# A change to a kernel

A Trainium2 kernel in raw Bass. Each change is traced through the code before it is run; then its result is given, and at the end why.

## The inputs

From the reference program:

~~~python
D_MODEL = 1024
BATCH = 1
SEQ = 512
DEPTH = 2
N_MEM = 256
N_MIXERS = 2
N_A = (DEPTH + 1) // 2
N_B = DEPTH // 2
MIX_WIDTH = D_MODEL
MEM_HEADS = 4
MEM_HEAD_DIM = MIX_WIDTH // 4 // MEM_HEADS
MEM_WIDTH = MEM_HEADS * MEM_HEAD_DIM
MIXER_WIDTH = MIX_WIDTH - MEM_WIDTH
GLA_HEADS = 4
GLA_DV = MIXER_WIDTH // GLA_HEADS
GLA_DK = GLA_DV // 2
GLA_HK = GLA_HEADS * GLA_DK
GLA_GATE_RANK = 16
GLA_GATE_TAU = 16.0
GLA_CHUNK = 64
GLA_IN = 2 * GLA_HK + MIXER_WIDTH + GLA_GATE_RANK + MEM_WIDTH + MIX_WIDTH
DIL_GROUPS = ((128, 1), (512, 4), (2048, 16))
DIL_HEADS = 6
DIL_HEAD_DIM = MIXER_WIDTH // DIL_HEADS
DIL_IN = len(DIL_GROUPS) * 3 * MIXER_WIDTH + MEM_WIDTH + MIX_WIDTH
ROPE_THETA = 500000.0
ROPE_DIM = DIL_HEAD_DIM // 4
NORM_EPS = 1e-6
GRID_W = 64
CTX_LEN = 256
MIX_WIDTH_2 = D_MODEL
NA_HEADS = 6
NA_HEAD_DIM = 64
NA_WIDTH = NA_HEADS * NA_HEAD_DIM
NA_WIN_H = 8
NA_WIN_W = 16
NA_QBLOCK = 16
NA_STRIP = NA_QBLOCK + NA_WIN_W
DIFF_HEADS = 4
DIFF_QK_DIM = 48
def setup_inputs(seed=0):
    out = dict(first_inputs(seed))
    for name, value in second_inputs(seed + 1).items():
        if name != "x":
            out[name + "_2"] = value
    return out
def setup_inputs(seed=0):
    import zlib
    import numpy as np
    out = dict(_drawn_inputs(seed))
    spreads = {}
    factors = {'mem_norm_w': 8.0,
     'norm_w': 2.84,
     'b_gate': 2.716,
     'gla_norm_w': 5.555,
     'na_rpb_2': 8.0,
     'diff_lk2_2': 8.0,
     'conv_b_2': 6.689,
     'conv_ln_b_2': 8.0}
    for name, (base, spread) in spreads.items():
        noise = np.random.default_rng([zlib.crc32(name.encode()), seed]).standard_normal(out[name].shape)
        drawn = base * np.exp(spread * noise) if base else spread * noise
        out[name] = __import__('jax').numpy.asarray(drawn.astype(out[name].dtype))
    for name, factor in factors.items():
        out[name] = (out[name] * factor).astype(out[name].dtype)
    return out
~~~

## The kernel

This version passes the check below. Parts that the changes do not touch are left out, as marked.

~~~python
# ... lines 1 to 4 stand in the diff
from concourse import mybir
ALU = mybir.AluOpType
ACT = mybir.ActivationFunctionType
F32 = mybir.dt.float32
I32 = mybir.dt.int32
F32R = mybir.dt.float32r
AX_X = mybir.AxisListType.X
P = 128
D = 1024
KT = D // P
T = 512
TT = T // P
NMEM = 256
CT = NMEM // P
EPS = 1e-6
BANK = 512
BANKS = 8
WCOLS = 512
WSLOTS = 3
WNARROW = 384
# ... lines 25 to 30 stand in the diff
GRANK = 16
GTAU = 16.0
BH, BD = 6, 128
BG = 3
DIL = 4
NH, ND = 6, 64
# ... lines 37 to 39 left out
DH, DD, DV = 4, 48, 96
# ... lines 41 to 46 left out
C_NK, C_NV, C_DK, C_DV, C_NQ, C_NG, C_DQ, C_DG, C_CA, C_CB, C_CG = (
# ... lines 48 to 55 stand in the diff
BIAS_OFF = (0, -8, -16)
# ... lines 57 to 88 left out
    for kind, block in enumerate((0, 1, 3)):
# ... lines 90 to 95 left out
def schedule():
    s = []
    add = lambda readers, *key: s.append((key, readers))
# ... lines 99 to 138 left out
    add("vv", "mPV", "A")
    add("", "wide", "wout", "A", 1)
# ... lines 141 to 147 stand in the diff
    for g in range(2):
        add("aav", "Bproj", 0, g)
# ... lines 150 to 186 stand in the diff
        both = l == 0
# ... lines 188 to 215 left out
        parts = [("av", "dF", l, "v", g) for g in range(3)] + [("av", "dF", l, "k", g) for g in range(3)]
# ... lines 217 to 249 left out
        items = diff_items(l)
# ... lines 251 to 280 left out
        for t in (TT, TT + 1, 0, 1, 2, 3) if both else range(TT):
            add("vv", "yo", l, t)
            if both and t == 0:
                add("vvvv", "hcT", 1)
    out, n, split = [], 0, 0
# ... lines 286 to 303 stand in the diff
def split_jobs(key):
    if key[0] in ("nq", "nvF", "Bproj") or key == ("nk", 0) or key == ("nkc", 1):
# ... lines 306 to 315 left out
    if key[0] in ("nq", "nvF", "gate", "dF") and n == 2 * groups:
# ... lines 317 to 320 left out
def hybrid_stack_kernel(nc, ins, consts, out):
    steps = schedule()
    base, readers, order_of = {}, [], {}
    for n, (key, who) in enumerate(steps):
        base[key] = len(readers)
        order_of[key] = n
# ... lines 327 to 336 left out
    with ExitStack() as ctx:
        def sb(name, shape, dt=F32):
            return ctx.enter_context(nc.sbuf_tensor(name, shape, dt))
        def sem(name):
            return ctx.enter_context(nc.semaphore(name))
        def dram(name, shape):
            return nc.dram_tensor(name, shape, F32, kind="Internal").ap()
        arena_cols = 29696
        with (nc.sbuf_tensor("arena", [P, arena_cols], F32) as arena, nc.sbuf_tensor("hT", [P, KT, T], F32) as hT,
              nc.sbuf_tensor("wring", [P, WSLOTS, KT * WCOLS], F32) as wring,
              nc.sbuf_tensor("branch", [P, KT, T], F32) as branch):
            pass
        arena_r = sb("arena_r", [P, arena_cols], F32R)
# ... lines 350 to 352 left out
        def at(off, *dims, parts=P):
            n = math.prod(dims)
            v = arena[0:parts, off:off + n]
            if len(dims) == 1:
                return v
            names = "abcde"[:len(dims)]
            sizes = {c: d for c, d in zip(names[1:], dims[1:])}
            return v.rearrange(f"p ({' '.join(names)}) -> p {' '.join(names)}", **sizes)
        ident = sb("ident", [P, P])
        vec = sb("vec", [P, V_ROWS + 2 * CW_ROWS])
        modv = sb("modv", [P, 2, 2, KT, 2])
        dil_mask = sb("dil_mask", [P, 3 * P])
        na_mask = sb("na_mask", [P, 3, GRID_H * STRIP])
        diff_rope = sb("diff_rope", [P, 2, TT, DD])
# ... lines 367 to 373 stand in the diff
            v = stat[:, cols[0]:cols[0] + n]
            cols[0] += n
            if len(dims) == 1:
                return v
            names = "abcde"[:len(dims)]
# ... lines 379 to 386 stand in the diff
        x = at(0, TT, D)
# ... lines 388 to 395 stand in the diff
        memraw = at(14720, CT, D)
        memn = at(18816, CT, D)
# ... lines 398 to 413 left out
        gdec = sb("gdec", [GK, GH, T // GCHUNK])
        mprob = at(6144, 8, 2, NMEM)
# ... lines 416 to 421 stand in the diff
        bo12 = at(26112, T)
# ... lines 423 to 485 left out
        psum_full = sem("psum_full")
        evac = {"a": sem("evac_scalar"), "v": sem("evac_vector")}
        w_full = [sem(f"w_full{i}") for i in range(WSLOTS)]
        vecs_in, vecs2_in, gla_in, const_in, mem_in, x_in = (sem(n) for n in (
            "vecs_in", "vecs2_in", "gla_in", "const_in", "mem_in", "x_in"))
        dve_chain, act_chain, pool_chain = sem("dve_chain"), sem("act_chain"), sem("pool_chain")
        silu_c, sq_done, rstd_ready, xn_ready = (sem(n) for n in ("silu_c", "sq_done", "rstd_ready", "xn_ready"))
        av_rounded, av_rest0, av_rest1 = sem("av_rounded"), sem("av_rest0"), sem("av_rest1")
        wide_hi, wide_lo_even, wide_lo_odd, out_hi, out_lo = (sem(n) for n in (
# ... lines 495 to 504 stand in the diff
        fw_in, xc_in, x_final, x_saved, x_back, pads_zero, lam_in, lam_dots, lam_exps, lam_ready = (sem(n) for n in (
            "fw_in", "xc_in", "x_final", "x_saved", "x_back", "pads_zero", "lam_in", "lam_dots", "lam_exps",
            "lam_ready"))
        rpb_saved, ebias_saved, bias_ready = (sem(n) for n in ("rpb_saved", "ebias_saved", "bias_ready"))
        bias_in = [sem("bias_in_even"), sem("bias_in_odd")]
        nv_saved, strips_in, na_negmax, na_probs, ctx_negmax, ctx_probs = (sem(n) for n in (
            "nv_saved", "strips_in", "na_negmax", "na_probs", "ctx_negmax", "ctx_probs"))
        diff_staged, diff_negmax, diff_w, o_sq, o_rstd, o_normed = (sem(n) for n in (
            "diff_staged", "diff_negmax", "diff_w", "o_sq", "o_rstd", "o_normed"))
        conv_done, ln_var, ln_rstd, ln_done = (sem(n) for n in ("conv_done", "ln_var", "ln_rstd", "ln_done"))
        gmul_in, y_sq, y_rstd, x_new, out_saved = (sem(n) for n in ("gmul_in", "y_sq", "y_rstd", "x_new", "out_saved"))
        def bank(key, i):
            return banks[(base[key] + i) % BANKS]
        def claim(pe, key, i):
            n = base[key] + i
            if n >= BANKS:
                pe.wait_ge(evac[readers[n - BANKS]], ordinal[n - BANKS])
            return bank(key, i)
        def full(eng, key, i):
            eng.wait_ge(psum_full, base[key] + i + 1)
            return bank(key, i)
        def read_by_pe(eng, key):
            eng.wait_ge(psum_full, base[key] + njobs[key])
        def evacuated(eng, key, i=-1):
            n = base[key] + i % njobs[key]
            eng.wait_ge(evac[readers[n]], ordinal[n])
        def cols_of(w, c0, n):
            return w.rearrange("(k p) c -> p k c", p=P)[:, :, c0:c0 + n]
        wa, wb, wout, wmem = ins["w_in_a"][0], ins["w_in_b"][0], ins["w_out"], ins["w_memkv"]
        chunks = [(("memkv", l), cols_of(wmem[l], 0, 512), 512, ("memkv", l)) for l in range(2)]
        chunks += [
# ... lines 536 to 541 left out
            (("qm", "A"), cols_of(wa, A_M, 256), 256, ("qm", "A")),
            (("gate", "A", 2), cols_of(wa, A_GATE + 768, 256), 256, ("gate", "A", 7)),
# ... lines 544 to 561 stand in the diff
            for name, c0, n, last in (
# ... lines 563 to 570 left out
        chunk_at = {name: n for n, (name, *_) in enumerate(chunks)}
        def chunk(pe, name):
            n = chunk_at[name]
            pe.wait_ge(w_full[n % WSLOTS], loaded(n))
            return slot(n)
        def loads(n):
            return 3 if chunks[n][0][0] == "Bproj" else 1
        def slot(n):
            c = chunks[n][2]
            return wring[:, n % WSLOTS, 0:KT * c].rearrange("p (k c) -> p k c", c=c)
        def loaded(n):
            return 16 * sum(loads(m) for m in range(n % WSLOTS, n + 1, WSLOTS))
# ... lines 583 to 590 stand in the diff
        before_mem = split_at[("Bproj", 1, 0), 0]
        split_starts = [("wout", "A"), ("wout", "B"), ("yo", 0, TT - 1)]
        split_bounds = [sum(split_jobs(key) for key, _ in steps[:order_of[start]]) for start in split_starts]
        def split_place(n):
# ... lines 595 to 600 stand in the diff
            third = sum(range(WSLOTS)) - sum(wide)
# ... lines 602 to 607 stand in the diff
            at_ = chunk_at["Av", min(i, 1)]
            c, k = chunks[at_][2], ((0, KT), (0, KT - 1), (KT - 1, KT))[i]
            rest = wring_r[:, at_ % WSLOTS, 0:KT * c].rearrange("p (k c) -> p k c", c=c)
            return at_, slot(at_)[:, k[0]:k[1]], av_hi[i], rest[:, k[0]:k[1]]
        def av_pair(half, k):
            i = 0 if half == 0 else 1 + k // (KT - 1)
            j = k - (KT - 1) * (i == 2)
            _, _, hi, rest = av_parts(i)
# ... lines 616 to 629 left out
        def last_use(n):
            key, g = split_list[n]
            if key == ("nk", 0) or key == ("nkc", 1):
                key = ("nkc", 0) if key[1] == 0 else ("nk", 1)
            last = max(i for i, (group, _) in enumerate(split_banks(key, njobs[key])) if group == g)
            return base[key] + last + 1
        def split_weights(n):
# ... lines 637 to 648 left out
            at_, u = chunk_at[name], split_place(n)
            m = GK if kind == "Aproj" else P
# ... lines 651 to 659 stand in the diff
        def split_place_free(eng, n):
            if n < UNITS:
                read_by_pe(eng, ("memkv", 1) if n == 0 else ("Aglow",))
                return
            for start, bound in zip(split_starts, split_bounds):
                if bound <= n < bound + UNITS:
                    if start[0] == "yo" and n < bound + 3:
# ... lines 667 to 675 stand in the diff
        norms = {}
        for ph, src, dst, nt in (("m", memraw, memn, CT), ("A", x, xn, TT), ("B", x, xn, TT), ("c0", xc, cxcn, CT),
# ... lines 678 to 686 left out
        d_max, d_neg, d_s, d_rec = (stats(4, 4) for _ in range(4))
        o_ss, o_rs = stats(TT + CT, DH), stats(TT + CT, DH)
# ... lines 689 to 697 stand in the diff
                for t in range(norms[ph][2]):
# ... lines 699 to 702 left out
        for ph in norms:
# ... lines 704 to 743 left out
        PT_TILES = (1, 2, 3, 4, 5, 6, 7, 8, 9, 10, 11, 12, 13, 14, 15)
# ... lines 745 to 751 stand in the diff
            for n in range(len(chunks)):
                name = chunks[n][0]
# ... lines 754 to 766 stand in the diff
                    n = 3 * l + kind
                    items.append((order_of[("BS", n - 1) if n else ("Bproj", 0, 0)], "ebias", (l, kind)))
# ... lines 769 to 777 left out
        def _(sp):
            def late_vectors():
                n_vec = 0
                def piece(r, c, src):
                    sp.dma_start(vrows2[r - V_EARLY:r - V_EARLY + src.shape[0], c:c + src.shape[1]], src).then_inc(vecs2_in, 16)
                    return 1
# ... lines 784 to 788 left out
                for l in range(2):
                    sw = ins["diff_subln_g_2"][l:l + 1]
                    for r in range(3):
                        f = r * P
                        while f < (r + 1) * P:
                            e = f % DV
                            n = min(DV - e, (r + 1) * P - f)
                            n_vec += piece(V_SUB + 3 * l + r, f - r * P, sw[:, e:e + n])
# ... lines 797 to 802 stand in the diff
                    sp.dma_start(lam_v[:, :, q, :], ins[name].partition_broadcast(P)).then_inc(lam_in, 16)
                sp.dma_start(wgu, ins["w_gate_up"][0]).then_inc(gla_in, 16)
# ... lines 805 to 811 left out
            sp.dma_start(memraw, ins["mem"][0].rearrange("(t p) d -> p t d", p=P)).then_inc(mem_in, 16)
            sp.wait_ge(vecs_in, VECS_IN)
            for _, what, arg in sync_items():
                if what == "chunk":
                    name, src, c, last = chunks[arg]
                    if arg >= WSLOTS:
# ... lines 818 to 829 stand in the diff
                    if arg == 0:
# ... lines 831 to 836 stand in the diff
                    for qq in range(16):
# ... lines 838 to 876 left out
                elif what == "x_again":
                    read_by_pe(sp, ("gate", "A", 7))
                    sp.dma_start(x, ins["x"][0].rearrange("(t p) d -> p t d", p=P)).then_inc(x_in, 16)
                elif what == "x0_back":
                    read_by_pe(sp, ("Bproj", BH - 1, BG - 1))
                    sp.wait_ge(x0_saved, 16 * TT)
                    sp.dma_start(x, x0_dram.rearrange("(t p) d -> p t d", p=P)).then_inc(x0_back, 16)
                elif what == "x_back":
                    l, last_q = arg
# ... lines 886 to 888 left out
                elif what == "gmul":
                    l, last_pv = arg
                    read_by_pe(sp, last_pv)
                    if l == 0:
                        read_by_pe(sp, ("dF", 0, "q", 2))
                        sp.dma_start(xc, ins["ctx_2"][0].rearrange("(t p) d -> p t d", p=P)).then_inc(xc_back, 16)
                    sp.wait_ge(gate_saved, 32 * (l + 1))
                    for c in range(2):
                        sp.dma_start(gmul[:, c], gate_dram[l, c].partition_broadcast(P)).then_inc(gmul_in, 16)
# ... lines 898 to 902 left out
        def _(pool):
            count = {"chain": 0}
            def chained(ins):
                count["chain"] += 1
                ins.then_inc(pool_chain, 1)
                pool.wait_ge(pool_chain, count["chain"])
# ... lines 909 to 920 left out
            for l in range(2):
                pool.dma_start(rpb_dram[l][0:RPB_PAD].rearrange("(a n) -> a n", a=1),
                               zeros[:, 0:RPB_PAD]).then_inc(rpb_saved, 16)
# ... lines 924 to 934 stand in the diff
                for t in range(norms[ph][2]):
                    norm_roots(ph, t)
            for key, _ in steps:
                kind = key[0]
                if kind == "modT":
                    l = key[1]
                    pool.wait_ge(gate_row, l + 1)
# ... lines 942 to 950 stand in the diff
                    evacuated(pool, key, 1)
# ... lines 952 to 954 left out
                    nc.gpsimd.tensor_tensor(gkin[:, b], gk[:, h], gt[:, b, 1], ALU.mult).then_inc(gla_keys, 1)
                    nc.gpsimd.tensor_tensor(gkout[:, b], gk[:, h], gt[:, b, 3], ALU.mult).then_inc(gla_keys, 1)
                elif kind == "split":
                    _, w, hi, rest = split_weights(key[1])
                    pool.wait_ge(split_hi, key[1] + 1)
                    nc.gpsimd.tensor_tensor(rest, w, hi.bitcast(F32), ALU.subtract).then_inc(split_lo, 1)
                elif key == ("Aw", 0):
                    _, w, hi, rest = av_parts(0)
                    pool.wait_ge(av_rounded, 1)
                    nc.gpsimd.tensor_tensor(rest, w, hi.bitcast(F32), ALU.subtract).then_inc(av_rest0, 1)
                elif kind == "wide":
                    for q in (0, 2):
# ... lines 967 to 975 stand in the diff
                        pool.wait_ge(gla_sq, 2 * h + i + 1)
# ... lines 977 to 1036 left out
        def _(act):
            count = {"chain": 0}
            def chained(ins):
                count["chain"] += 1
                ins.then_inc(act_chain, 1)
                act.wait_ge(act_chain, count["chain"])
            def free(ins):
                ins.then_inc(evac["a"], 1)
# ... lines 1045 to 1058 left out
            for key, _ in steps:
# ... lines 1060 to 1082 left out
                elif kind == "wide":
# ... lines 1084 to 1090 left out
                    for q in range(4):
                        at_, w, hi, _ = wide_parts(name, l, n, q)
                        if q == 0:
                            act.wait_ge(w_full[at_ % WSLOTS], loaded(at_))
                        move(hi, w).then_inc(wide_hi, 1)
                elif kind == "outs":
# ... lines 1097 to 1101 left out
                    elif l == "A":
                        read_by_pe(act, ("gate", "A", 7))
# ... lines 1104 to 1110 stand in the diff
                            evacuated(act, ("doT", l, st), k - 3)
# ... lines 1112 to 1164 left out
                elif kind == "Ao":
                    h = key[1]
                    for i in range(2):
# ... lines 1168 to 1176 left out
                            ins_ = move(go[:, t, h * GV:(h + 1) * GV], b[:, j * GV:(j + 1) * GV], gla_rs[:, h, t:t + 1])
# ... lines 1178 to 1184 stand in the diff
                    free(move(qmem[key[1]][:, 0], full(act, key, 0)[:, :]))
                elif kind == "mS":
                    ph = "AB".index(key[1])
                    for i in range(8):
                        b = bank(key, i)
                        act.wait_ge(mem_negmax, 8 * ph + i + 1)
# ... lines 1191 to 1375 left out
        def _(dve):
            count = {"chain": 0}
            taps = {"lat": 0, "ctx": 0}
            def chained(ins_):
                count["chain"] += 1
                ins_.then_inc(dve_chain, 1)
                dve.wait_ge(dve_chain, count["chain"])
            def free(ins_):
                return ins_.then_inc(evac["v"], 1)
            def mul(out, a, b):
                return nc.vector.tensor_tensor(out, a, b, ALU.mult)
            def scaled(out, a, s):
                return nc.vector.tensor_scalar(out, a, s, None, ALU.mult)
# ... lines 1389 to 1431 left out
            for key, _ in steps:
# ... lines 1433 to 1438 left out
                elif kind == "vecT":
# ... lines 1440 to 1454 left out
                    for l in range(2):
                        chained(nc.vector.tensor_tensor(lam[:, l:l + 1], lam_st[:, l, 1:2], lam_st[:, l, 0:1], ALU.subtract))
# ... lines 1457 to 1494 stand in the diff
                        c = V_MEM + 2 * i
                        scaled(memT[:, 2 * i], b[:, 0:NMEM], vec[:, c:c + 1])
                        free(scaled(memT[:, 2 * i + 1], b[:, NMEM:], vec[:, c + 1:c + 2]))
                elif kind == "wide":
                    for q in (1, 3):
                        _, w, hi, rest = wide_parts(*key[1:], q)
# ... lines 1501 to 1503 left out
                elif kind == "outs":
                    name, l, st, rows = key[1:]
                    hi, lo = out_parts[st]
# ... lines 1507 to 1510 left out
                elif key == ("Aw", 1):
                    for i in (1, 2):
                        _, w, hi, rest = av_parts(i)
# ... lines 1514 to 1543 left out
                elif kind == "Aproj":
# ... lines 1545 to 1559 left out
                    last = by_chunk(t3)[:, :, GCHUNK - 1:GCHUNK].to_broadcast([GK, T // GCHUNK, GCHUNK])
                    nc.vector.tensor_tensor(by_chunk(t4), last, by_chunk(t3), ALU.subtract).then_inc(gla_cum, 1)
# ... lines 1562 to 1564 left out
                    mul(gq[:, h], gq[:, h], t1).then_inc(gla_qin, 1)
# ... lines 1566 to 1572 stand in the diff
                                                   full(dve, key, 0)[:, :].rearrange("p (t q) -> p t q", q=P)))
# ... lines 1574 to 1592 left out
                elif kind == "mS":
                    ph = "AB".index(key[1])
                    def mem_normalise(i):
                        evacuated(dve, key, i)
                        chained(nc.vector.reciprocal(m_rec[:, ph, i], m_sum[:, ph, i]))
                        mul(mprob[:, i], mprob[:, i],
                            m_rec[:, ph, i].unsqueeze(2).to_broadcast([P, 2, NMEM])).then_inc(mem_probs, 1)
                    for i in range(8):
                        b = full(dve, key, i)
                        chained(nc.vector.reduce_max(m_max[:, ph, i], b[:, :].rearrange("p (h m) -> p h m", h=2), AX_X))
                        scaled(m_neg[:, ph, i], m_max[:, ph, i], -mem_scale).then_inc(mem_negmax, 1)
# ... lines 1604 to 1606 left out
                elif kind == "mT":
# ... lines 1608 to 1613 stand in the diff
                        free(mul(branch[:, 6 + j], full(dve, key, j)[:, :], branch[:, 6 + j]))
# ... lines 1615 to 1620 left out
                elif kind == "wout":
# ... lines 1622 to 1624 left out
                    if ph == "B":
                        dve.wait_ge(x0_back, 16)
# ... lines 1627 to 1633 left out
                    for t in range(TT):
                        for n in range(2):
                            cut = x[:, t, n * BANK:(n + 1) * BANK]
                            free(nc.vector.tensor_tensor(cut, full(dve, key, 2 * t + n)[:, :], cut, ALU.add))
                        if ph == "B":
                            dve.wait_ge(rstd_ready, norm_no["F", t])
                            nc.vector.scalar_tensor_tensor(x[:, t], x[:, t], norms["F"][4][:, t:t + 1], fw,
                                                           ALU.mult, ALU.mult).then_inc(x_final, 1)
# ... lines 1642 to 1645 left out
                elif kind == "Bproj":
                    h, g = key[1:]
                    if h >= 2:
# ... lines 1649 to 1660 stand in the diff
                    chained(nc.vector.stream_shuffle(bswap, rot, [(i + 16) % 32 for i in range(32)]))
                    chained(mul(bswap, bswap, tab(1)))
# ... lines 1663 to 1668 stand in the diff
                    if h == 0:
# ... lines 1670 to 1941 left out
        def _(pe):
            def done(ins_):
                ins_.then_inc(psum_full, 1)
            def product(out, pairs):
                pairs = list(pairs)
                for i, (lhsT, rhs) in enumerate(pairs):
                    ins_ = nc.tensor.matmul(out, lhsT, rhs, start=i == 0, stop=i == len(pairs) - 1)
                return ins_
# ... lines 1950 to 1986 left out
            def turn(out, in_):
                n = in_.shape[0]
                return nc.tensor.transpose(out, in_, ident[0:n, 0:n])
            def norm_in(ph):
                pe.wait_ge(xn_ready, norm_pe[ph])
            for key, _ in steps:
# ... lines 1993 to 1996 left out
                elif kind == "vecT":
                    pe.wait_ge(vecs2_in, VECS2_IN)
# ... lines 1999 to 2001 left out
                    for f in range(CF):
                        ins_ = turn(b[:, late + f * CW_ROWS:late + (f + 1) * CW_ROWS], crows[:, f * P:(f + 1) * P])
                    done(ins_)
# ... lines 2005 to 2023 stand in the diff
# ... lines 2024 to 2386 left out
def kernel(**inputs):
# ... lines 2388 to 2390 left out
    arrays, ins, consts = {}, {}, {}
# ... lines 2392 to 2394 left out
        ins[name] = nc.dram_tensor(f"in_{name}", a.shape, mybir.dt.from_np(a.dtype), kind="ExternalInput").ap()
    for name, a in constants().items():
        arrays[f"const_{name}"] = a
        consts[name] = nc.dram_tensor(f"const_{name}", a.shape, mybir.dt.from_np(a.dtype), kind="ExternalInput").ap()
# ... lines 2399 to 2402 left out
~~~

## The check

Each version is built for the chip and then run in the instruction-level simulator with its race detector on. The run must end, and the outputs must be finite and agree with the reference within bounds. A version can fail by a data race, a semaphore race, a deadlock, NaN or inf, wrong values, a read of memory that it has not written, or a refusal by the build. The simulator fills memory that was never written with NaN and refuses most reads of bytes that still belong to an earlier tile.

## Change 1, to the kernel above

~~~diff
--- before.py
+++ after.py
@@ -1,4 +1,5 @@
 from contextlib import ExitStack
+import itertools
 import math
 import numpy as np
 import concourse.bass as bass
@@ -25,6 +26,7 @@
 MODC = 384
 MODS = 3 * D // MODC
 UNITS = 4
+B_UNITS = 6
 MH, MD = 4, 64
 GH, GK, GV = 4, 96, 192
 GCHUNK = 64
@@ -48,8 +50,9 @@
     0, 384, 768, 1152, 1536, 1920, 2304, 2688, 3072, 3328, 3584)
 A_Q, A_K, A_V, A_G, A_M, A_GATE = 0, 384, 768, 1536, 1552, 1808
 V_C, V_MEM, V_NORM, V_GPRE, V_GPOST, V_GLA, V_SUB, V_CB, V_LG, V_LB = 0, 16, 24, 40, 56, 72, 75, 81, 85, 89
+V_BM = 93
 V_EARLY = V_GLA
-V_ROWS = 93
+V_ROWS = V_BM + 2 * 3 * D // P
 CW_ROWS = 2 * TAPS
 STRIP_START = (0, 8, 24, 32)
 BIAS_KIND = (0, 1, 1, 2)
@@ -141,7 +144,7 @@
     add("", "outs", "wout", "A", 0, (6, 7))
     add("v" * 8, "wout", "A")
     add("v" * 8, "hT", "B")
-    for i in range(8):
+    for i in range(5):
         add("a", "gate", "B", i)
     add("av", "qm", "B")
     add("a" * 8, "mS", "B")
@@ -150,37 +153,33 @@
     add("av" * 4, "mT", "B")
     add("aav", "Bproj", 0, 2)
     add("vv", "mPV", "B")
-    def modulation(j):
-        if 0 < j <= MODS:
-            add("v", "mod", 0, j - 1)
-        if j < MODS:
-            add("", "modv", j)
+    chunk_no = itertools.count()
+    def modulation():
+        l, j = divmod(next(chunk_no), MODS)
+        add("v", "mod", l, j)
+        if j == MODS - 1:
+            add("", "modT", l)
     for h in range(BH):
         add("aaavvvv", "BS", h)
+        modulation()
         if h + 1 < BH:
-            if h:
-                modulation(2 * h - 1)
             add("aav", "Bproj", h + 1, 0)
+            modulation()
             add("", "Bw", h)
             add("aav", "Bproj", h + 1, 1)
+            modulation()
             add("avav", "BT", h)
-            modulation(2 * h)
             add("aav", "Bproj", h + 1, 2)
-            if 2 * h == MODS:
-                add("v", "modT", 0)
         else:
-            for j in range(MODS - 2):
-                if j == MODS - 4:
-                    add("", "Bw", h)
-                add("v", "mod", 1, j)
+            add("a", "gate", "B", 5)
+            add("", "Bw", h)
+            add("a", "gate", "B", 6)
+            add("a", "gate", "B", 7)
             add("avav", "BT", h)
         add("va", "BPV", h)
     add("", "outs", "wout", "B", 0, (6, 7, 0, 1, 2, 3, 4))
-    add("v", "mod", 1, MODS - 2)
     add("", "outs", "wout", "B", 0, (5,))
     add("", "wide", "wout", "B", 0)
-    add("v", "mod", 1, MODS - 1)
-    add("v", "modT", 1)
     add("", "wide", "wout", "B", 1)
     add("v" * 8, "wout", "B")
     for l in range(2):
@@ -286,18 +285,20 @@
     count = lambda part: sum(split_jobs(key) for key, _ in part)
     wide = [i for i, (key, _) in enumerate(s) if key in (("wout", "A"), ("wout", "B")) or key == ("yo", 0, TT - 1)]
     bounds = [count(s[:i]) for i in wide] + [count(s)]
+    heads = count(s[:[key for key, _ in s].index(("Bproj", 1, 0))])
     for key, readers in s:
         if key == ("Aw", 1):
             out.append((("split", 0), ""))
             split = 1
+        units = B_UNITS if heads <= n < bounds[1] else UNITS
         if split_jobs(key) or key in (("hT", "B"), ("hT", "C0"), ("hcT", 1)) or (key[0] == "BS" and key[1] + 1 < BH):
-            while split < min(n + UNITS - (key[0] in ("Bproj", "BS") or key == ("hcT", 1)), min(b for b in bounds if b > n)):
+            while split < min(n + units - (key[0] in ("Bproj", "BS") or key == ("hcT", 1)), min(b for b in bounds if b > n)):
                 out.append((("split", split), ""))
                 split += 1
             n += split_jobs(key)
         out.append((key, readers))
-        if key[0] == "Bproj" and key[1] > 0 and key[1:] != (BH - 1, BG - 1):
-            while split < min(n + UNITS - 1, min(b for b in bounds if b > n)):
+        if key[0] == "Bproj" and key[1] > 0:
+            while split < min(n + units - (key[2] > 0), min(b for b in bounds if b > n)):
                 out.append((("split", split), ""))
                 split += 1
     return out
@@ -367,7 +368,7 @@
         siluc = sb("siluc", [P, KT, 2])
         subw = sb("subw", [P, 2, 3])
         lam = sb("lam", [P, 2])
-        stat = sb("stat", [P, 600])
+        stat = sb("stat", [P, 800])
         cols = [0]
         def stats(*dims):
             n = math.prod(dims)
@@ -379,8 +380,8 @@
             sizes = {c: d for c, d in zip(names[1:], dims[1:])}
             return v.rearrange(f"p ({' '.join(names)}) -> p {' '.join(names)}", **sizes)
         minus_half = stats(4)
-        pick = stats(2, 2)
         gatev = stats(2, KT)
+        modcol = stats(2, 3 * KT, 2)
         conv_w = vec[:, V_ROWS:].rearrange("p (f r) -> p f r", f=CF)
         hT_hi = hT_r[:, :, :]
         hT_lo = arena_r[:, 0:KT * T].rearrange("p (k t) -> p k t", k=KT)
@@ -388,8 +389,7 @@
         memk = at(4096, 2, 2, NMEM)
         memv = at(5120, 2, CT, MH * MD)
         xn = at(6144, TT, D)
-        modrow = at(10240, 3 * D, parts=2)
-        modacc = at(13312, 2, MODC)
+        mslot = at(10240, KT, MODC)
         vrows = at(14336, P, parts=V_EARLY)
         vrows2 = at(27552, P, parts=V_ROWS - V_EARLY)
         crows = at(27680, CW, parts=CW_ROWS)
@@ -416,6 +416,7 @@
         mprobT = at(10240, MH, CT, T)
         qmem = {"A": at(14336, 2, T), "B": at(25088, 2, T)}
         bqk = at(14336, 2, BG, 2, T)
+        bgates = at(14336, 2, T)
         bvT = at(20480, 2, BG, T)
         bv = at(23552, BG, TT, BD)
         bswap = at(25088, 2, T, parts=32)
@@ -495,10 +496,10 @@
             "wide_hi", "wide_lo_even", "wide_lo_odd", "out_hi", "out_lo"))
         split_hi, split_lo, hi_ready, x0_saved, x0_back, xc_back = (sem(n) for n in (
             "split_hi", "split_lo", "hi_ready", "x0_saved", "x0_back", "xc_back"))
-        bmod_in, mod_sums, gate_row, gate_saved = (sem(n) for n in ("bmod_in", "mod_sums", "gate_row", "gate_saved"))
+        mod_in, gate_row, gate_saved = (sem(n) for n in ("mod_in", "gate_row", "gate_saved"))
         gla_abs, gla_soft, gla_cum, gla_exps, gla_qin, gla_keys, gla_sq, gla_rstd, gla_zero = (sem(n) for n in (
             "gla_abs", "gla_soft", "gla_cum", "gla_exps", "gla_qin", "gla_keys", "gla_sq", "gla_rstd", "gla_zero"))
-        mem_negmax, mem_probs = sem("mem_negmax"), sem("mem_probs")
+        mem_negmax, mem_probs, mem_gated = sem("mem_negmax"), sem("mem_probs"), sem("mem_gated")
         rope_in, rope_done, dil_negmax, dil_probs, st_saved, st_in, dil_diff, dil_exp, dil_weighted, dil_out = (
             sem(n) for n in ("rope_in", "rope_done", "dil_negmax", "dil_probs", "st_saved", "st_in", "dil_diff",
                              "dil_exp", "dil_weighted", "dil_out"))
@@ -544,18 +545,15 @@
         ]
         chunks += [(("wout", "A", n), cols_of(wout[0], n * 512, 512), 512, ("wout", "A")) for n in range(2)]
         rest = BG * 3 * BH * BD
-        for n, c in ((0, 384), (1, 384), (2, 256)):
-            chunks.append((("gate", "B", n), cols_of(wb, rest + 256 + n * WNARROW, c), c, ("gate", "B", min(3 * n + 2, 7))))
+        gate_b = lambda n: (("gate", "B", n), cols_of(wb, rest + 256 + (0, 384, 640)[n], (384, 256, 384)[n]),
+                            (384, 256, 384)[n], ("gate", "B", (2, 4, 7)[n]))
+        chunks += [gate_b(0), gate_b(1)]
         chunks += [(("qm", "B"), cols_of(wb, rest, 256), 256, ("qm", "B"))]
-        mods = [[(("mod", l, j), cols_of(ins["w_mod_2"][l], j * MODC, MODC), MODC, ("mod", l, j) if l else ("modv", j))
-                 for j in range(MODS)] for l in range(2)]
         for h in range(BH):
             for g in range(BG):
                 src = wb[:, g * 2304:(g + 1) * 2304].rearrange("(k p) (s c) -> p k s c", p=P, s=3)
                 chunks.append((("Bproj", h, g), src[:, :, :, h * BD:(h + 1) * BD], 384, ("Bproj", h, g)))
-                if h and g and 2 * (h - 1) + g - 1 < MODS:
-                    chunks.append(mods[0][2 * (h - 1) + g - 1])
-        chunks += mods[1]
+        chunks.append(gate_b(2))
         chunks += [(("wout", "B", n), cols_of(wout[1], n * 512, 512), 512, ("wout", "B")) for n in range(2)]
         for l in range(2):
             w2, wo2 = ins["w_in_2"][l], ins["w_out_2"][l]
@@ -583,8 +581,11 @@
         def slot4(n):
             return wring[:, n % WSLOTS, 0:KT * 384].rearrange("p (k s c) -> p k s c", s=3, c=BD)
         def gate_chunk(ph, i):
-            if ph in "AB":
+            if ph == "A":
                 return ("gate", ph, i // 3), (i % 3) * P
+            if ph == "B":
+                n = (i >= 3) + (i >= 5)
+                return ("gate", ph, n), (i - (0, 3, 5)[n]) * P
             return (f"g{i // 3}", int(ph[1])), (i % 3) * P
         split_list = [(key, g) for key, _ in steps for g in range(split_jobs(key))]
         split_at = {job: n for n, job in enumerate(split_list)}
@@ -595,6 +596,10 @@
             m = n - split_bounds[2]
             if n < split_bounds[0]:
                 return (n + 1) % UNITS
+            if n < before_mem:
+                return n % UNITS
+            if n < split_bounds[1]:
+                return (n - before_mem) % B_UNITS
             if m < 0:
                 return n % UNITS
             wide = [chunk_at["yo", 0, i] % WSLOTS for i in range(2)]
@@ -602,6 +607,15 @@
             if m < UNITS:
                 return (third, WSLOTS, WSLOTS + 1, wide[0])[m]
             return (third, WSLOTS, wide[1], wide[0])[m % UNITS]
+        def split_room(n):
+            u = split_place(n) - WSLOTS
+            if n < split_bounds[0]:
+                return 28672
+            if n < before_mem:
+                return 26112
+            if n < split_bounds[1]:
+                return (4096, 5120, 13312)[u]
+            return 24576 if n < split_bounds[2] else 6144 + KT * P * u
         av_hi = [arena_r[:, off:off + n * c].rearrange("p (k c) -> p k c", c=c)
                  for off, n, c in ((23440, KT, 384), (10240, KT - 1, 384 + GRANK), (26512, 1, 384 + GRANK))]
         def av_parts(i):
@@ -651,9 +665,7 @@
             if u < WSLOTS:
                 hi = wring_r[:, u, KT * WNARROW:KT * (WNARROW + m)]
             else:
-                lo = (28672 if n < split_bounds[0] else 26112 if n < before_mem else 4096 if n < split_bounds[1] else 24576 if n < split_bounds[2] else
-                      6144 + KT * P * (u - WSLOTS))
-                hi = arena_r[:, lo:lo + KT * m]
+                hi = arena_r[:, split_room(n):split_room(n) + KT * m]
             width = chunks[at_][2]
             rest = wring_r[:, at_ % WSLOTS, 0:KT * width].rearrange("p (k c) -> p k c", c=width)[:, :, c0:c0 + m]
             return at_, slot(at_)[:, :, c0:c0 + m], hi.rearrange("p (k c) -> p k c", c=m), rest
@@ -667,9 +679,11 @@
                         start = ("yo", 0, TT + CT - 1)
                     read_by_pe(eng, start)
                     return
-            eng.wait_ge(psum_full, last_use(n - UNITS))
-            if before_mem <= n < before_mem + UNITS:
+            if before_mem <= n < before_mem + B_UNITS:
                 read_by_pe(eng, ("mPV", "B"))
+                if split_place(n) >= WSLOTS:
+                    return
+            eng.wait_ge(psum_full, last_use(max(m for m in range(n) if split_place(m) == split_place(n))))
         hi_keys = [key for key, _ in steps if key[0] in ("hT", "hcT")]
         def hi_at(key, k):
             return KT * hi_keys.index(key) + k + 1
@@ -689,9 +703,9 @@
         ln_st, ln_mv, ln_rs = stats(6), stats(2, 2, 2), stats(2, 2)
         y_ss, y_rs = stats(2, 2), stats(2, 2)
         lam_st = stats(2, 2)
-        lam_v = sb("lam_v", [P, 2, 4, DD])
+        lam_v = at(28048, 2, 4, DD)
         lam_junk = at(28000, DD)
-        assert cols[0] <= 600, cols[0]
+        assert cols[0] <= 800, cols[0]
         norm_no, n_tiles = {}, 0
         for ph in norms:
             if ph != "C0":
@@ -745,7 +759,9 @@
         DS_BANK = {0: (0, 0), 1: (1, 0), 2: (0, 1), 3: (1, 1), 4: (3, 0), 5: (2, 0), 6: (3, 1)}
         DS_LAST = (2, 3, 5, 6)
         VECS_IN = 16 * 7
-        VECS2_IN = 16 * 20
+        VECS2_IN = 16 * 21
+        def mod_key(n):
+            return ("mod", *divmod(n, MODS))
         block = ctx.enter_context(nc.Block())
         def sync_items():
             items = []
@@ -754,13 +770,17 @@
                 free = order_of[chunks[n - WSLOTS][3]] if n >= WSLOTS else -1
                 if name[:2] == ("wout", "A"):
                     free = order_of[("gate", "A", 7)]
+                if name[:2] == ("wout", "B"):
+                    free = order_of[("Bproj", BH - 1, BG - 1)]
                 if name[0] == "yo":
                     free = max(free, order_of[("dF", name[1], "q", 2)])
                 items.append((free, "chunk", n))
             items.append((order_of[("gate", "A", 7)], "x_again", None))
             items.append((order_of[("Bproj", BH - 1, BG - 1)], "x0_back", None))
+            for n in range(2 * MODS):
+                items.append((order_of[mod_key(n - 1) if n else ("mPV", "B")], "mod", n))
             for h in range(BH):
-                items.append((order_of[("BS", h)], "stats", h))
+                items.append((order_of[mod_key(3 * h)] + 0.5, "stats", h))
             for l in range(2):
                 items.append((order_of[("nv", l)], "strips", l))
                 for kind in range(3):
@@ -797,6 +817,7 @@
                             f += n
                 for r, name in ((V_CB, "conv_b_2"), (V_LG, "conv_ln_g_2"), (V_LB, "conv_ln_b_2")):
                     n_vec += piece(r, 0, ins[name].rearrange("l (r c) -> (l r) c", c=P))
+                n_vec += piece(V_BM, 0, ins["b_mod_2"].rearrange("l (r c) -> (l r) c", c=P))
                 sp.dma_start(crows, ins["conv_w_2"].rearrange("l k c -> (l k) c")).then_inc(vecs2_in, 16)
                 assert 16 * (n_vec + 1) == VECS2_IN, n_vec
                 for q, name in enumerate(("diff_lq1_2", "diff_lk1_2", "diff_lq2_2", "diff_lk2_2")):
@@ -818,12 +839,11 @@
                         last = chunks[arg - WSLOTS][3]
                         if name[:2] == ("wout", "A"):
                             read_by_pe(sp, ("gate", "A", 7))
+                        if name[:2] == ("wout", "B"):
+                            read_by_pe(sp, ("Bproj", BH - 1, BG - 1))
                         if name[0] == "yo":
                             read_by_pe(sp, ("dF", name[1], "q", 2))
-                        if last[0] == "modv":
-                            sp.wait_ge(mod_sums, last[1] + 1)
-                        else:
-                            read_by_pe(sp, last)
+                        read_by_pe(sp, last)
                     for i in range(loads(arg)):
                         dst, part = (slot(arg), src) if loads(arg) == 1 else (slot4(arg)[:, :, i], src[:, :, i])
                         sp.dma_start(dst, part).then_inc(w_full[arg % WSLOTS], 16)
@@ -831,6 +851,10 @@
                         sp.dma_start(x, ins["x"][0].rearrange("(t p) d -> p t d", p=P)).then_inc(x_in, 16)
                     if arg == 2:
                         late_vectors()
+                elif what == "mod":
+                    read_by_pe(sp, mod_key(arg - 1) if arg else ("mPV", "B"))
+                    _, l, j = mod_key(arg)
+                    sp.dma_start(mslot, cols_of(ins["w_mod_2"][l], j * MODC, MODC)).then_inc(mod_in, 16)
                 elif what == "ebias":
                     l, kind = arg
                     sp.wait_ge(rpb_saved, 48 * (l + 1))
@@ -924,11 +948,6 @@
                 pool.dma_start(rpb_dram[l][RPB_PAD + RPB:].rearrange("(a n) -> a n", a=1), zeros).then_inc(rpb_saved, 16)
                 pool.dma_start(rpb_dram[l][RPB_PAD:RPB_PAD + RPB],
                                ins["na_rpb_2"][l].rearrange("h r c -> (h r c)")).then_inc(rpb_saved, 16)
-            def load_mod(l):
-                pool.dma_start(modrow, ins["b_mod_2"][l].partition_broadcast(2)).then_inc(bmod_in, 16)
-            for j in range(2):
-                nc.gpsimd.memset(pick[:, j, j:j + 1], 1.0).then_inc(gla_zero, 1)
-                nc.gpsimd.memset(pick[:, j, 1 - j:2 - j], 0.0).then_inc(gla_zero, 1)
             nc.gpsimd.memset(gA, 0.0).then_inc(gla_zero, 1)
             nc.gpsimd.memset(gS[:, 0], 0.0).then_inc(gla_zero, 1)
             for ph in "mA":
@@ -942,9 +961,6 @@
                     for c in range(2):
                         pool.dma_start(gate_dram[l, c].rearrange("(k p) -> p k", p=P), gatev[:, c],
                                        allow_slow_non_contiguous=True).then_inc(gate_saved, 16)
-                    if l == 0:
-                        pool.wait_ge(gate_saved, 32)
-                        load_mod(1)
                 elif kind == "Aproj":
                     h = key[1]
                     b = h % 2
@@ -967,9 +983,6 @@
                         _, w, hi, rest = wide_parts(*key[1:], q)
                         pool.wait_ge(wide_hi, wide_hi_count(*key[1:], q))
                         nc.gpsimd.tensor_tensor(rest, w, hi.bitcast(F32), ALU.subtract).then_inc(wide_lo_even, 1)
-                elif key == ("mPV", "B"):
-                    read_by_pe(pool, key)
-                    load_mod(0)
                 elif kind == "Ao":
                     h = key[1]
                     for i in range(2):
@@ -1104,7 +1117,7 @@
                         evacuated(act, ("mPV", "A") if 6 in rows else ("AoT",))
                     else:
                         read_by_pe(act, ("Bproj", BH - 1, BG - 1))
-                        evacuated(act, ("mPV", "B"))
+                        act.wait_ge(mem_gated, 2)
                         act.wait_ge(dil_out, max(k for k in rows if k < BH) + 1)
                     for k in rows:
                         if name == "yo" and 3 <= k < 6:
@@ -1178,7 +1191,8 @@
                         free(ins_)
                 elif kind == "gate":
                     ph, i = key[1:]
-                    free(nc.scalar.activation(branch[:, i], full(act, key, 0)[:, :], ACT.Silu))
+                    dst = bgates[:, i - 6] if ph == "B" and i >= 6 else branch[:, i]
+                    free(nc.scalar.activation(dst, full(act, key, 0)[:, :], ACT.Silu))
                     if njobs[key] == 2:
                         free(nc.scalar.activation(cbranch[:, i], full(act, key, 1)[:, 0:NMEM], ACT.Silu))
                 elif kind == "qm":
@@ -1457,38 +1471,24 @@
                         chained(nc.vector.tensor_scalar(lam[:, l:l + 1], lam[:, l:l + 1], lam_init[l], None, ALU.subtract))
                 elif kind == "mod":
                     l, j = key[1:]
-                    cut = modrow[:, j * MODC:(j + 1) * MODC]
-                    dve.wait_ge(bmod_in, 16 * (l + 1))
-                    free(nc.vector.tensor_tensor(cut, full(dve, key, 0)[0:2, 0:MODC], cut, ALU.add))
-                elif kind == "modv":
-                    j = key[1]
-                    n = chunk_at["mod", 0, j]
-                    w = slot(n)
-                    dve.wait_ge(w_full[n % WSLOTS], loaded(n))
-                    if j:
-                        read_by_pe(dve, ("mod", 0, j - 1))
-                    for k in range(KT):
-                        for c in range(2):
-                            if k == 0:
-                                ins_ = scaled(modacc[:, c], w[:, k], siluc[:, k, c:c + 1])
-                            else:
-                                ins_ = nc.vector.scalar_tensor_tensor(modacc[:, c], w[:, k], siluc[:, k, c:c + 1],
-                                                                      modacc[:, c], ALU.mult, ALU.add)
-                        if k < KT - 1:
-                            chained(ins_)
-                    ins_.then_inc(mod_sums, 1)
+                    n = MODC // P
+                    r = V_BM + l * 3 * KT + j * n
+                    free(nc.vector.tensor_tensor(modcol[:, l, j * n:(j + 1) * n],
+                                                 full(dve, key, 0)[:, 0:2 * n].rearrange("p (n c) -> p n c", c=2),
+                                                 vec[:, r:r + n].unsqueeze(2).to_broadcast([P, n, 2]), ALU.add))
                 elif kind == "memkv" and key[1] == 0:
                     for t in range(TT):
                         norm_scale("A", t)
                 elif kind == "modT":
                     l = key[1]
-                    b = full(dve, key, 0)[:, 0:6 * KT].rearrange("p (s k c) -> p s k c", s=3, c=2)
+                    b = modcol[:, l].rearrange("p (s k) c -> p s k c", s=3)
+                    evacuated(dve, ("mod", l, MODS - 1))
                     per_feature = lambda r: vec[:, r + l * KT:r + (l + 1) * KT].unsqueeze(2).to_broadcast([P, KT, 2])
                     nc.vector.scalar_tensor_tensor(modv[:, l, 0], b[:, 1], 1.0, per_feature(V_GPRE), ALU.add, ALU.mult)
                     if l == 1:
                         dve.wait_ge(gate_saved, 32)
+                    nc.vector.tensor_copy(modv[:, l, 1], b[:, 0])
                     mul(gatev.rearrange("p c k -> p k c"), b[:, 2], per_feature(V_GPOST)).then_inc(gate_row, 1)
-                    free(nc.vector.tensor_copy(modv[:, l, 1], b[:, 0]))
                 elif kind == "memT":
                     for i in (1, 3):
                         b = full(dve, key, i)
@@ -1566,7 +1566,7 @@
                 elif kind == "AA":
                     h = key[1]
                     if h == 0:
-                        dve.wait_ge(gla_zero, 6)
+                        dve.wait_ge(gla_zero, 2)
                     if h >= 2:
                         read_by_pe(dve, ("Ao", h - 2))
                     free(nc.vector.copy_predicated(gA[:, h % 2], gmask.unsqueeze(1).to_broadcast([P, TT, P]),
@@ -1608,6 +1608,14 @@
                     for i in range(1, 8, 2):
                         free(nc.vector.tensor_copy(mprobT[:, i % 2::2, :, (i // 2) * P:(i // 2 + 1) * P],
                                                    full(dve, key, i)[:, :].rearrange("p (h k q) -> p h k q", h=2, k=CT)))
+                elif key == ("mPV", "B"):
+                    for j in range(2):
+                        free(nc.vector.tensor_copy(branch[:, 6 + j], full(dve, key, j)[:, :]))
+                elif key[:2] == ("gate", "B") and key[2] >= 6:
+                    evacuated(dve, key)
+                    evacuated(dve, ("mPV", "B"))
+                    i = key[2]
+                    mul(branch[:, i], branch[:, i], bgates[:, i - 6]).then_inc(mem_gated, 1)
                 elif kind == "mPV":
                     for j in range(2):
                         evacuated(dve, ("gate", key[1], 6 + j))
@@ -1649,12 +1657,6 @@
                         read_by_pe(dve, ("BS", h - 2))
                     if (h, g) == (0, 0):
                         dve.wait_ge(rope_in, 16)
-                    b, dst = full(dve, key, 2), bvT[:, h % 2, g]
-                    if g == 0:
-                        free(nc.vector.tensor_copy(dst, b[:, :]))
-                    else:
-                        free(nc.vector.tensor_copy(dst.rearrange("p (b i) -> p b i", b=DIL),
-                                                   b[:, :].rearrange("p (i b) -> p b i", b=DIL)))
                     evacuated(dve, key, 1)
                     rot = bqk[0:32, h % 2, g]
                     tab = lambda c: dil_rope[:, 2 * (g > 0) + c].unsqueeze(1).to_broadcast([32, 2, T])
@@ -1663,6 +1665,12 @@
                     chained(mul(rot, rot, tab(0)))
                     nc.vector.tensor_tensor(rot, rot, bswap, ALU.add).then_inc(rope_done, 1)
                     dve.wait_ge(rope_done, BG * h + g + 1)
+                    b, dst = full(dve, key, 2), bvT[:, h % 2, g]
+                    if g == 0:
+                        free(nc.vector.tensor_copy(dst, b[:, :]))
+                    else:
+                        free(nc.vector.tensor_copy(dst.rearrange("p (b i) -> p b i", b=DIL),
+                                                   b[:, :].rearrange("p (i b) -> p b i", b=DIL)))
                 elif kind == "BS":
                     h = key[1]
                     p = h % 2
@@ -2005,19 +2013,10 @@
                 elif kind == "mod":
                     l, j = key[1:]
                     pe.wait_ge(silu_c, 1)
+                    pe.wait_ge(mod_in, 16 * (l * MODS + j + 1))
                     b = claim(pe, key, 0)
-                    if l == 0:
-                        pe.wait_ge(mod_sums, j + 1)
-                        done(product(b[0:2, 0:MODC], ((pick[:, c], modacc[:, c]) for c in range(2))))
-                    else:
-                        w = chunk(pe, key)
-                        done(product(b[0:2, 0:MODC], ((siluc[:, k], w[:, k]) for k in range(KT))))
-                elif kind == "modT":
-                    l = key[1]
-                    evacuated(pe, ("mod", l, MODS - 1))
-                    b = claim(pe, key, 0)
-                    for c in range(3 * KT):
-                        ins_ = turn(b[:, 2 * c:2 * c + 2], modrow[:, c * P:(c + 1) * P])
+                    for i in range(MODC // P):
+                        ins_ = product(b[:, 2 * i:2 * i + 2], ((mslot[:, k, i * P:(i + 1) * P], siluc[:, k]) for k in range(KT)))
                     done(ins_)
                 elif (split_jobs(key) and kind != "Aproj") or kind in ("nk", "nkc"):
                     for i, (g, context) in enumerate(split_banks(key, njobs[key])):
~~~

### Trace

1. The hunks in order:
- Constants: `B_UNITS = 6`, `V_BM = 93`, `V_ROWS = 93 + 48 = 141`.
- Schedule: gates B 5, 6, 7 move from before `("qm","B")` to head h = 5. One `mod` step per `modulation()` call; `modT` loses its PSUM job; `modv` is gone.
- Split emission: six units between `heads` and `bounds[1]`.
- SBUF: `stat` 600 to 800; `pick` out, `modcol` in; `modrow`/`modacc` out, `mslot` in at 10240; `bgates` at 14336; `lam_v` into the arena at 28048.
- Semaphores: `mod_in` and `mem_gated` added; `bmod_in` and `mod_sums` removed.
- Chunks: gate B cut 384/256/384, the last piece after all Bproj chunks; mod chunks leave `wring`.
- Split places: `split_room`, six places, a new wait in `split_place_free`.
- SP: `mod` loads, a `wout B` wait, a `b_mod_2` piece, `VECS2_IN` 21.
- Pool: `load_mod` and the `pick` memsets go. ACT: `outs` waits `mem_gated`; gates 6 and 7 go to `bgates`.
- DVE: mod, modT, mPV B, the late gate multiply, `gla_zero` 2, bvT copy after rope.
- PE: `mod` makes columns directly.

2. Does the modulation count close? `modulation()` runs 3 times for each of h = 0..4 and once for h = 5, so 16 = 2 × MODS. Trip 0 gives (0,0), trip 7 gives (0,7) with `modT 0` at h = 2, trip 15 gives (1,7) with `modT 1` at h = 5. The numbers match the 16 `mod` loads.

3. Is `mslot` ordered? It covers 10240..13312 inside `mprobT` (10240..14336). Load 0 follows `read_by_pe(sp, ("mPV", "B"))`, and load n follows `mod` n-1 on PE. PE waits `mod_in` 16·(n+1), with only one load in flight. Both directions hold against the printed tenants.

4. `mod` product: stationary [128,128], moving `siluc[:, k]` [128,2], output [128,2], fp32. Three groups run one after another in one bank, so a later start clears bits but not finished data. DVE adds `vec[:, V_BM + 24l + 3j ...]` broadcast over c into `modcol[:, l, 3j:3j+3]`; the shapes are [P,3,2] throughout.

5. Who writes the bias rows? `piece(V_BM, 0, ...)` loads 48 rows of 128, one more increment, hence 21. `vrows2` becomes 69 partitions, under 128. The transposing lines 1999 to 2001 are left out.

6. `modT`: DVE waits `evacuated(dve, ("mod", l, 7))`, then reads `modcol`. The copy to `modv` now precedes the multiply that increments `gate_row`; the overwrite of `gatev` at l = 1 keeps `gate_saved` 32. Any unseen wait on a `modT` job cannot be judged. `gla_zero` falls by the four removed memsets, 6 to 2. `stat` grows by 96 - 4 = 92 over at most 600, under 800. SBUF shrinks overall because `lam_v` (1536 bytes) leaves.

7. Six split places: relative units 0..44 are the Bproj columns for h = 1..5, and 45, 46, 47 are gates 5, 6, 7. Places 3, 4, 5 are arena 4096, 5120 and 13312, each 1024 columns, holding `memk`, `memv` and the tail of `mprobT`. All are last read by mPV B at the latest, and the first six units wait for it. Units 6 onward wait for the same place's previous unit.

8. Could `wout B`, 512 wide, overwrite a hi part in a `wring` tail? The last units with places 0..2 are 42..44, which are Bproj(5,2), and the load waits for that key. Gates 5..7 have places 45 % 6 = 3, 4 and 5, in the arena. The `wout B` slots replace Bproj(5,1) and Bproj(5,2), while the gate chunk keeps the third slot. This closes.

9. In the third region m = 6 moves to `wide[1]`, whose previous same-numbered unit is far back, so `last_use` is weak there. The single ordered counter `split_hi` points to one rounding engine, which at m = 3 already waited for the `yo` start. No gap appears from the printed lines.

10. `bgates` covers `bqk[:, 0, 0]`, last read by BS 4. ACT writes it after `full` of gate 6, later on PE than BS 4. DVE copies mPV B to `branch[:, 6 + j]`, then multiplies after `evacuated(dve, key)`; ACT `outs` waits `mem_gated` 2. Ordered.

11. What else assumed that Bproj(5,2) was the last use of the phase B activations? The high/low scheme keeps `hT_lo = arena_r[:, 0:KT * T]`, columns 0..4096. `x = at(0, TT, D)` is also columns 0..4096. The residual is parked in `x0_dram` and brought back by:
`read_by_pe(sp, ("Bproj", BH - 1, BG - 1))`
`sp.wait_ge(x0_saved, 16 * TT)`
`sp.dma_start(x, x0_dram...)`.
The diff leaves these and the item `(order_of[("Bproj", BH - 1, BG - 1)], "x0_back", None)` unchanged.

12. The end of the new head loop is Bproj(5,2), BPV 4, BS 5, mod 15, `modT 1`, gate B 5, Bw 5, gate B 6, gate B 7, BT 5, BPV 5. Gates are split jobs taking the same PE branch as Bproj (`split_jobs(key) and kind != "Aproj"`). That product body is left out, but phase A shows the same use: `x_again` refills `x` only after `("gate", "A", 7)`. Gates 5..7 therefore read `hT_lo` after the count SP waits for.

13. Does an earlier SP item hold `x0_back` behind the gates? Those just ahead of it are the gate B 2 chunk (free at Bproj(5,0)), mod 14 (after mod 13), mod 15 (after mod 14) and the two `wout B` chunks (Bproj(5,1) and Bproj(5,2)). The next chunk, which waits on gate B 7, and stats 5 sort later. `x0_saved` belongs to the early save. Nothing orders the DMA write after the gate matmuls, and the Trainium skill has DMA and engines running independently unless a semaphore joins them.

14. Weighing: steps 2 to 10 close on printed lines apart from the omitted ones named. Step 11 is a write of 0..4096 that no semaphore orders after the gate reads on any schedule. The race detector should report it before values are compared; wrong gates would be the secondary symptom. The forecast is a data race between the `x0_back` load and gate B 5 to 7 reading `hT_lo`.

Verdict before the run: it fails with a data race (chance of passing: 6 in 100).

### Result

The version failed with a data race.

~~~text
RaceCondition: Single-core race (core 0)
READ(arena_r) without proper synchronization with prior op WRITE(arena) that updates x0_back to 16, but this READ only waited on x0_back >= 0. The prior op is SDMA packets on HWDGE queue of SP (qSPDynamicHW) engines 0,1,2,3,4,5,6,7,8,9,10,11,12,13,14,15 (#249 on engine 0).
Prior Instruction I-374 :  SP DMACopy wait:S[x0_saved]>=64 out=[dt.float32@arena_set:[[29696, 128], [1024, 4], [1, 1024]]] in=[dt.float32@x0_dram_set:[[1024, 128], [131072, 4], [1, 1024]]] queue=qSPDynamicHW mode=Copy oob_is_err=True cce_op=AluOpType.bypass single_packet=False ant_dge_precooked=True  update:S[x0_back]+=16
Current Instruction I-11231 :  PE Matmult out=[dt.float32@bank0_set:[[512, 128], [1, 512]]] in=[dt.float32r@arena_r_set:[[29696, 128], [1, 512]], dt.float32r@arena_r_set+4096:[[29696, 128], [1, 128]]] start_tensor_calc=False stop_tensor_calc=False tile_size=(128, 128) tile_position=(0, 0) 
~~~

## Trying a fix

Steps 11 to 13 found this. The PE matmul I-11231 reads `arena_r` from column 0 (`hT_lo`) and from 4096, place 3 of `split_room`, which unit 45, gate B 5, holds. I-374 is the `x0_back` load, with only `x0_saved` among its printed waits.

~~~diff
--- before.py
+++ after.py
@@ -777,5 +777,5 @@
                 items.append((free, "chunk", n))
             items.append((order_of[("gate", "A", 7)], "x_again", None))
-            items.append((order_of[("Bproj", BH - 1, BG - 1)], "x0_back", None))
+            items.append((order_of[("gate", "B", 7)], "x0_back", None))
             for n in range(2 * MODS):
                 items.append((order_of[mod_key(n - 1) if n else ("mPV", "B")], "mod", n))
@@ -903,5 +903,5 @@
                     sp.dma_start(x, ins["x"][0].rearrange("(t p) d -> p t d", p=P)).then_inc(x_in, 16)
                 elif what == "x0_back":
-                    read_by_pe(sp, ("Bproj", BH - 1, BG - 1))
+                    read_by_pe(sp, ("gate", "B", 7))
                     sp.wait_ge(x0_saved, 16 * TT)
                     sp.dma_start(x, x0_dram.rearrange("(t p) d -> p t d", p=P)).then_inc(x0_back, 16)
~~~

Gate B 7 is the last phase B reader of `hT_lo`, so waiting for its PSUM job orders the whole load after those reads. Its own inputs need no `x0_back`, and the moved item sorts after the chunk it needs, so no cycle shows. ACT `outs` already follow gate 7 through `mem_gated`. The main risk is a second race in left-out lines, such as a later tenant of columns 4096, 5120 or 13312. Chance of passing: 77 in 100.

The patched version passed the check.

The run confirms that the two moved lines suffice; the patched version was not run on a chip. The patch cures the fault and keeps the late gates, giving up the overlap of the `x` refill with gates 5 to 7 and with the steps between Bproj(5,2) and them. The item move was not tested alone. ACT `outs` still names Bproj(5,2), which `mem_gated` 2 covers. That unit 45 is gate B 5, and that gate 7 reads `hT_lo` last, rests on left-out lines.

## Why change 1 failed

The rule comes from the code and the message: an arena region may be refilled only after its last reader. Before the change all eight B gates ran before `("qm", "B")`, so the old wait on Bproj(5,2) covered them too.

A chip could be harmed: the Trainium skill's architecture overview calls unsynchronised access to the same memory a real hazard, so a gate could multiply residual values (not run).

The trace in hindsight. Steps 11 to 13 decided it. Step 13 is false in a detail: "the two `wout B` chunks (Bproj(5,1) and Bproj(5,2))". The override sets `free` to the order of `("Bproj", BH - 1, BG - 1)` for both, which still sorts them early.

Step 12 inferred the gates' read of `hT_lo` from phase A because the product body is left out; the message and the pass of the patched version bear it out. Step 7's three units per Bproj also rests on left-out lines, and the operand at 4096 agrees with it. Step 9 rests partly on left-out lines.

To carry over. When a change moves consumers of a buffer later in the schedule, find every wait that names the old last consumer, and check above all the DMA that refills the same columns under another name.
